# A change to a kernel

A Trainium2 kernel in raw Bass. Each change is traced through the code before it is run; then its result is given, and at the end why.

## The inputs

From the reference program:

~~~python
D_MODEL = 2048
BATCH = 1
SEQ = 256
DEPTH = 2
D_MIX = D_MODEL
HEAD_DIM = 128
N_HEADS_A = 8
N_HEADS_B = 8
D_A = N_HEADS_A * HEAD_DIM
D_B = N_HEADS_B * HEAD_DIM
IDX_HEADS = 16
IDX_DIM = 64
TOPK_MAX = 256
Q_BLOCK = 128
RET_CHUNK = 128
N_BUCKETS = 32
MAX_EXACT = 16
MAX_DISTANCE = 128
ROPE_BASE = 10000.0
EPS = 1e-6
IN_SIZES = (D_A, HEAD_DIM, HEAD_DIM, D_A, IDX_HEADS * IDX_DIM, IDX_DIM, IDX_HEADS, D_B, D_B, D_B, D_B)
N_IN = 2 * D_A + 2 * HEAD_DIM + IDX_HEADS * IDX_DIM + IDX_DIM + IDX_HEADS + 4 * D_B
DEPTH_2 = 1
PLE_DIM = 256
D_CONV = D_MODEL // 2
CONV_K = 3
D_REC = D_MODEL // 2
HG_HEAD_DIM = 128
HG_HEADS = D_REC // HG_HEAD_DIM
HG_VDIM = D_REC // HG_HEADS
CHUNK = 64
LB_FLOOR = 1e-30
IN_SPLITS = [D_CONV, D_CONV, D_CONV, D_CONV,
             D_REC, D_REC, D_REC, D_REC,
             D_MODEL, D_MODEL]
IN_COLS = sum(IN_SPLITS)
_drawn_inputs = setup_inputs
def setup_inputs(seed=0):
    out = dict(first_inputs(seed))
    for name, value in second_inputs(seed + 1).items():
        if name != "x":
            out[name + "_2"] = value
    return out
def setup_inputs(seed=0):
    import zlib
    import numpy as np
    out = dict(_drawn_inputs(seed))
    spreads = {}
    factors = {'q_norm_gain': 8.0,
     'k_norm_gain': 8.0,
     'ret_norm_gain': 4.968,
     'norm_mix_g_2': 4.236,
     'hg_norm_g_2': 64.0,
     'ple_norm_g_2': 64.0,
     'final_norm_g_2': 7.743,
     'p_2': 8.0,
     'w_ple_gate_2': 8.0,
     'w_ple_proj_2': 8.0}
    for name, (base, spread) in spreads.items():
        noise = np.random.default_rng([zlib.crc32(name.encode()), seed]).standard_normal(out[name].shape)
        drawn = base * np.exp(spread * noise) if base else spread * noise
        out[name] = __import__('jax').numpy.asarray(drawn.astype(out[name].dtype))
    for name, factor in factors.items():
        out[name] = (out[name] * factor).astype(out[name].dtype)
    return out
~~~

## The kernel

This version passes the check below. Parts that the changes do not touch are left out, as marked.

~~~python
from contextlib import ExitStack, contextmanager
import math
import numpy as np
import concourse.bass as bass
from concourse import mybir
F32 = mybir.dt.float32
F32R = mybir.dt.float32r
I32 = mybir.dt.int32
U8 = mybir.dt.uint8
ALU = mybir.AluOpType
ACT = mybir.ActivationFunctionType
AX = mybir.AxisListType.X
ds = bass.ds
P = 128
D = 2048
S = 256
M = S // P
KT = D // P
DEPTH = 2
HD = 128
NH = 8
# ... lines 22 to 24 left out
NB = 32
# ... lines 26 to 28 left out
CH = 512
# ... lines 30 to 40 left out
N_IN = GB + DA
NCH = N_IN // CH
# ... lines 43 to 45 left out
C_MASK = C_ID + P
C_INV = C_MASK + 2 * P
# ... lines 48 to 50 left out
C_EPS = C_B + NB
C_HPI = C_EPS + 1
C_PW = C_HPI + 1
C_N = C_PW + 2
V1 = {"b_mod": (0, 96), "norm_gain": (96, 32)}
V2, _at = {}, 0
for _n, _k in (("c", 16), ("norm_mix_g_2", 16), ("hg_norm_g_2", 8), ("ple_norm_g_2", 16), ("conv_w_2", 24),
               ("lb_param_2", 8), ("ret_norm_gain", 16), ("q_norm_gain", 2), ("k_norm_gain", 2)):
    V2[_n] = (_at, _k)
# ... lines 60 to 66 stand in the diff
def constants():
    k = np.zeros((P, C_N), np.float32)
    k[:, C_ID:C_ID + P] = np.eye(P)
    r = np.arange(P)
    k[:, C_MASK:C_MASK + P] = (r[None, :] >= r[:, None])
    k[:, C_MASK + P:C_MASK + 2 * P] = 1.0
    half = HD // 2
    k[:, C_INV:C_INV + half] = np.float32(10000.0) ** (-np.arange(half, dtype=np.float32) / np.float32(half))
    lg = np.log1p(-np.exp2(-5.0 - np.arange(NH)))
# ... lines 76 to 90 left out
class Seen:
    def __init__(self, eng, sem, start=0):
        self.eng, self.sem, self.n, self.i, self.per, self.base = eng, sem, start, None, 0, 0
    def next(self, more=1):
        self.n += more
        return self.n + self.base if self.i is None else self.i * self.per + (self.base + self.n)
    def skip(self, n):
        self.n += n
    def ahead(self, n):
        v = self.next(n)
        self.n -= n
        return v
# ... lines 103 to 113 left out
def build(nc, x, c, positions, rel_bias, norm_gain, w_mod, b_mod, w_in, q_norm_gain, k_norm_gain, ret_norm_gain,
# ... lines 115 to 117 left out
    with ctx:
        def sb(name, shape, dt=F32):
            return ctx.enter_context(nc.sbuf_tensor(name, shape, dt))
        def sem(name):
            return ctx.enter_context(nc.semaphore(name))
        xres = sb("xres", [P, M, D])
        ht_hi = sb("ht_hi", [P, KT, S], F32R)
        ht_lo = sb("ht_lo", [P, KT, S], F32R)
        proj = sb("proj", [P, M, 8192])
# ... lines 127 to 130 left out
        kst = sb("kst", [P, C_N])
        lvm = sb("lvm", [P, 5, P], U8)
        vcol = sb("vcol", [P, P + NV2])
        modc = sb("modc", [P, DEPTH * 48])
        acol = sb("acol", [P, DEPTH * KT])
        lbc = sb("lbc", [P, 3 * NH])
        cs = proj[:, 1, N_IN + 384:N_IN + 640].rearrange("p (a m d) -> p a m d", a=2, m=M)
# ... lines 138 to 140 left out
        st = sb("st", [P, 64])
# ... lines 142 to 146 left out
        eps = kst[:, C_EPS:C_EPS + 1]
# ... lines 148 to 158 left out
        pcol = proj[:, 1, 2562:2564]
        ang = proj[:, 1, 2564:2692].rearrange("p (m d) -> p m d", m=M)
        ang_n = proj[:, 1, 2692:2820].rearrange("p (m d) -> p m d", m=M)
        lb_t = proj[:, 1, 2820:2836].rearrange("p (a h) -> p a h", a=2)
        def one(ap, k):
            return ap[:, k:k + 1]
        def v1(n, i=0, k=1):
            return vcol[:, V1[n][0] + i:V1[n][0] + i + k]
        def v2(n, i=0, k=1):
            return vcol[:, P + V2[n][0] + i:P + V2[n][0] + i + k]
        bias = scr[:, 0:3072].rearrange("p (h k) -> p h k", h=NH)
# ... lines 170 to 200 left out
        def of_layer(l):
            return lambda k: (one(acol, l * KT + k), one(modc, l * 48 + k))
        def of_outputs(l):
            return lambda k: (None if k < NH else v2("ret_norm_gain", l * NH + k - NH), None)
        acc = ctx.enter_context(nc.psum_tensor("acc", [P, 2, M, CH], F32))
# ... lines 206 to 209 left out
        s_x = sem("s_x")
# ... lines 211 to 220 left out
        acc_taken = sem("acc_taken")
        dve_link = sem("dve_link")
        dve_passed = sem("dve_passed")
        act_link = sem("act_link")
        pool_link = sem("pool_link")
# ... lines 226 to 231 stand in the diff
        gate_bc = sem("gate_bc")
        onehot_ready = sem("onehot_ready")
        bias_product_ready = sem("bias_product_ready")
# ... lines 235 to 240 stand in the diff
        turned = sem("turned")
        turn_hi = sem("turn_hi")
        turn_lo = sem("turn_lo")
        proj_ready = sem("proj_ready")
        x_ready = sem("x_ready")
# ... lines 246 to 270 left out
        rot_done = sem("rot_done")
# ... lines 272 to 282 left out
        lb_exp = sem("lb_exp")
# ... lines 284 to 310 left out
        fin_g = sem("fin_g")
        fin_ready = sem("fin_ready")
        s_out = sem("s_out")
        x_rows = x[0].rearrange("(m p) d -> p m d", p=P)
        out_rows = out[0].rearrange("(m p) d -> p m d", p=P)
# ... lines 316 to 327 left out
        REC, GATES, CONV = 4096, 8192, 0
# ... lines 329 to 331 left out
        def _(sp):
            free = Seen(sp, raw_read)
            sp.dma_start(vcol[0:96, 0:P], b_mod.rearrange("l (k p) -> (l k) p", p=P)).then_inc(s_vec, 16)
            sp.dma_start(vcol[96:128, 0:P], norm_gain.rearrange("l (k p) -> (l k) p", p=P)).then_inc(s_vec, 16)
            for name, ap in (("c", c), ("norm_mix_g_2", norm_mix_g_2), ("hg_norm_g_2", hg_norm_g_2),
# ... lines 337 to 340 left out
                sp.dma_start(xn[o:o + k, 0, 0, :], ap.rearrange("l (k p) -> (l k) p", p=P)).then_inc(s_vec, 16)
            o, k = V2["conv_w_2"]
            sp.dma_start(xn[o:o + k, 0, 0, :], conv_w_2[0].rearrange("t (k p) -> (t k) p", p=P)).then_inc(s_vec, 16)
            sp.dma_start(kst[:, :], consts).then_inc(s_const, 16)
            sp.dma_start(scr[:, 5376:6016], levels.rearrange("p n t -> p (n t)")).then_inc(s_const, 16)
            def pieces(src, col, n, width=CH, kts=4):
                for j in range(RAW):
                    sp.wait_ge(raw_read, free.next(2))
                    sp.dma_start(raw[:, j, 0:kts, 0:width], src(j, col, width)).then_inc(raw_landed[j], 16)
            def with_mod(src, col, mod, mod_col):
                for j in range(4):
                    for n, (w, at) in enumerate(((src, col), (mod, mod_col))):
                        slot = (2 * j + n) % RAW
                        sp.wait_ge(raw_read, free.next(2))
                        sp.dma_start(raw[:, slot, :, :], w(j, at, CH)).then_inc(raw_landed[slot], 16)
# ... lines 356 to 377 left out
            for col, n in W2_PARTS:
                with loop(sp, n, {free: 8}) as i:
                    pieces(full(wi2), col + i * CH, CH)
            with loop(sp, 4, {free: 8}) as i:
                pieces(two, i * CH, CH)
            with loop(sp, 4, {free: 8}) as i:
                pieces(full(wo2), i * CH, CH)
            with loop(sp, 4, {free: 8}) as i:
                pieces(full(wg2), i * CH, CH)
# ... lines 387 to 395 stand in the diff
            pe.sem_inc(turned, 2)
            pe.sem_inc(mod_summed, 2)
            pe.sem_inc(qn_turned, 2)
# ... lines 399 to 401 left out
            taken = Seen(pe, acc_taken)
            t_in, t_lo = Seen(pe, turn_in), Seen(pe, turn_lo)
            def gemm(turns, halves, group, width=CH, side=None, side_per=None, mods=0, drain=True,
                     turning=None):
# ... lines 406 to 412 left out
                def body(t, first):
                    for x, (slot, kts) in enumerate(halves):
                        buf = x // group % 2
                        if turning is not None and first and x < 8:
# ... lines 417 to 420 left out
                            if x == 7:
                                pe.wait_ge(turn_lo, t_lo.ahead(2))
                        if x % group == 0:
                            pe.wait_ge(acc_taken, taken.next())
# ... lines 425 to 441 left out
                if drain:
                    pe.wait_ge(acc_taken, taken.ahead(2))
# ... lines 444 to 469 left out
            m_taken = Seen(pe, mod_taken)
            def mod_sums(b):
                pe.wait_ge(mod_taken, m_taken.next())
# ... lines 473 to 500 left out
            def index_start(t, x, first):
                if x == 12:
                    pe.wait_ge(acc_taken, taken.ahead(1))
# ... lines 504 to 524 left out
            def heads(t, x, first):
                if first and x == 0:
                    pe.wait_ge(kt_ready, ktt.next())
                    pe.wait_ge(mod_taken, m_taken.ahead(1))
# ... lines 529 to 552 left out
            def retention(l, u):
                p, n = u // 6, u % 6
                for b in range(2):
                    h = 2 * p + b
                    if n == 0:
                        pe.wait_ge(rot_done, rd.next())
# ... lines 559 to 563 left out
                    if n == 2:
                        if p == 0:
                            pe.wait_ge(y_ready, yr.ahead(2))
# ... lines 567 to 571 left out
                    if n == 4:
                        pe.wait_ge(rst_ready, rs.next())
                        pe.wait_ge(acc_taken, 2 + (NCH + 1 + 4) * l + (12 if p < 2 else 13))
                        v = [proj[:, m, VB + h * HD:VB + (h + 1) * HD] for m in range(M)]
                        pe.matmul(sps[:, b, 0:P], rst[:, b, 0:P], v[0], start=True, stop=True)
                        pe.matmul(sps[:, b, P:S], rst[:, b, P:S], v[0], start=True, stop=False)
# ... lines 578 to 583 stand in the diff
                gemm(1, chunk_halves(2), 8, mods=2 * (l == 0), side=sparse_keys, drain=False)
                gemm(2, chunk_halves(2), 8, side=heads, side_per={a: 4 for a in (qn, qtr, prb, ptr, yr)}, drain=False)
                gemm(1, chunk_halves(2), 8, side=lambda t, x, first: retention(l, x), drain=False)
                gemm(1, chunk_halves(1), 8, width=TAIL, side=lambda t, x, first: retention(l, 16 + x), drain=False)
                pe.wait_ge(mod_taken, m_taken.ahead(1))
                pe.wait_ge(acc_taken, taken.ahead(2))
                pe.transpose(tps[0:KT, 0, 0:P], modc[:, l * 48 + 32:l * 48 + 48], ident).then_inc(gate_turned, 1)
                pe.wait_ge(gate_rows, gt.next())
                pe.wait_ge(ret_taken, rt.ahead(2))
# ... lines 593 to 655 left out
            pe.wait_ge(cv_y, cy.ahead(2))
# ... lines 657 to 661 left out
            pe.wait_ge(turn_lo, t_lo.ahead(2))
            gemm(1, [(j, (0, 1)) for j in range(4)], 1)
        @block.scalar
        def _(act):
            act.sem_inc(acc_taken, 2)
# ... lines 667 to 672 left out
            act.dma_start(xres[:, :, :], x_rows).then_inc(s_x, 16)
# ... lines 674 to 677 left out
            def link(ins):
                ins.then_inc(act_link, 1)
                act.wait_ge(act_link, linked.next())
            linked = Seen(act, act_link)
            def split(turns, nh, group, width=CH, halves=2, evac=None, side=None, side_per=None, mods=0,
                      prior=None, flush=True, turning=None, scales=None):
                gb = nh // group
                def take(g, b):
                    act.wait_ge(split_used, results.next(group))
                    evac(g, b)
                def body(t, first):
                    for x in range(nh):
                        j = x // halves % RAW
                        if x // 8 < mods:
                            j = 2 * j % RAW
                            if x % halves == 0:
                                landed[j + 1].skip(16)
                        if x % halves == 0:
                            act.wait_ge(raw_landed[j], landed[j].next(16))
                        act.wait_ge(split_used, slot_free.next())
                        act.activation(w_hi[:, x % SPL, :, 0:width],
                                       raw[:, j, 2 * (x % halves):2 * (x % halves) + 2, 0:width],
                                       ACT.Copy).then_inc(hi_ready, 1)
                        if turning is not None and first and turning <= 2 * x < 16:
                            for k in (2 * x, 2 * x + 1):
                                turn_tile(k, *(scales(k) if scales else (None, None)))
                        if x % group == min(3, group - 1):
                            g = x // group - 1
                            if evac and not (first and x < group):
                                take(t * gb + g, g % 2)
                            if first and x < group and prior:
                                at, n = prior
                                act.wait_ge(split_used, results.next(8))
                                at(n, n % 2)
                        if side:
                            side(t, x, first)
                body(0, True)
                if turns > 1:
                    per = {slot_free: nh, results: nh if evac else 0, **(side_per or {})}
                    per.update({s: 16 * nh // (RAW * halves) + 16 * mods for s in landed})
                    with loop(act, turns - 1, per) as i:
                        body(i + 1, False)
                if not evac:
                    results.skip(turns * nh)
                elif flush:
                    take(turns * gb - 1, (turns * gb - 1) % 2)
            def turn_tile(k, scale, bias):
                act.wait_ge(turned, t_out.next())
                kw = {n: v for n, v in (("scale", scale), ("bias", bias)) if v is not None}
# ... lines 727 to 746 stand in the diff
                    act.wait_ge(onehot_ready, oh.next())
                if h % 4 == 0:
                    act.wait_ge(bias_added, added.next())
                r = act.activation(btmp[:, h // 4, h % 4, :], onehot[:, ds(bucket_at, 1), :].rearrange("p a k -> p (a k)"),
                                   ACT.Copy, scale=rbt[:, ds(bucket_at * NH + h, 1)])
                if h % 4 == 3:
                    r.then_inc(bias_product_ready, 1)
            act.wait_ge(s_rb, 16)
# ... lines 755 to 760 stand in the diff
            rr, ktn, qtn, dr = (Seen(act, s) for s in (sums_ready, k_turned, qi_turned, dots_ready))
            qnt, mx, pbt = Seen(act, qn_turned, 2), Seen(act, max_ready), Seen(act, probs_turned)
            rqt_t, rout, rvar = Seen(act, rqk_turned), Seen(act, ret_out), Seen(act, ret_var)
            gtu, grd, gout = Seen(act, gate_turned), Seen(act, gate_rows), Seen(act, gate_out)
            def bias_done():
                act.wait_ge(bias_added, 2 + 2 * NB)
            def to_proj(width=CH, func=ACT.Copy, base=0, step=CH, wait=None):
                def evac(g, b):
                    if wait:
                        wait()
                    act.activation(proj[:, :, ds(base + g * step, width)], acc[:, b, :, 0:width], func)\
# ... lines 772 to 782 stand in the diff
                        if x >= 8:
                            bias_beside(B_FIRST, B_A, x - 8, 24)
                def index_keys(t, x, first):
                    if l == 0:
                        bias_beside(B_FIRST, B_A, 8 + x, 24)
# ... lines 788 to 804 left out
                def norms(t, x, first):
# ... lines 806 to 809 left out
                    if x == 4 or x == 13:
                        a, z = (4, 9) if x == 4 else (0, 4)
                        act.wait_ge(sums_ready, rr.next())
                        act.activation(st[:, 24:42].rearrange("p (m h) -> p m h", m=M)[:, :, a:z],
                                       st[:, 4:22].rearrange("p (m h) -> p m h", m=M)[:, :, a:z],
                                       ACT.Sqrt, bias=eps, scale=1.0 / HD).then_inc(root_ready, 1)
                    if x == 8:
                        act.wait_ge(acc_taken, first_acc + 5)
                        act.activation(proj[:, :, GA:GA + DA], proj[:, :, GA:GA + DA], ACT.Silu).then_inc(ga_ready, 1)
                    if x == 14:
                        act.wait_ge(k_turned, ktn.next())
                        act.activation(ktile, tps[:, 0, S:2 * S], ACT.Copy, scale=v2("k_norm_gain", l)).then_inc(kt_ready, 1)
# ... lines 822 to 825 left out
                def heads(t, x, first):
# ... lines 827 to 834 left out
                    if n == 7:
                        for b in range(2):
                            act.wait_ge(max_ready, mx.next())
                            act.activation(lg[:, b, 0:P], lg[:, b, 0:P], ACT.Exp, bias=st[:, 44 + 2 * b:45 + 2 * b],
                                           accum_out=st[:, 48 + 2 * b:49 + 2 * b])
                            act.activation(lg[:, b, P:384], lg[:, b, P:384], ACT.Exp, bias=st[:, 45 + 2 * b:46 + 2 * b],
                                           accum_out=st[:, 49 + 2 * b:50 + 2 * b]).then_inc(probs_ready, 1)
                def retention(u):
# ... lines 843 to 847 left out
                    if u % 6 == 2 and u >= 8:
                        for b in range(2):
                            act.wait_ge(ret_out, rout.next())
                            for m in range(M):
                                q = C_QG + m * NH + 2 * (u // 6 - 1) + b
                                r = act.activation(ro[:, b, m, :], sps[:, b, m * P:(m + 1) * P], ACT.Copy,
                                                   scale=kst[:, q:q + 1])
                            r.then_inc(ret_taken, 1)
                    if u % 6 == 3 and u >= 9:
                        act.wait_ge(ret_var, rvar.next())
                        act.activation(st[:, 0:4], mv[:, :, 1], ACT.Sqrt, bias=eps).then_inc(ret_root, 1)
# ... lines 859 to 864 stand in the diff
                split(1, 16, 8, evac=ends, mods=2 * (l == 0), side=norms, prior=(down2, 1), flush=False)
                split(2, 16, 8, evac=up8, side=heads, side_per={qnt: 4, mx: 4, pbt: 4}, prior=(ends, 1), flush=False)
                probs_columns()
                split(1, 16, 8, evac=up12, side=lambda t, x, first: retention(x), prior=(up8, 3), flush=False)
                split(1, 8, 8, width=TAIL, evac=to_proj(TAIL, base=NCH * CH), side=lambda t, x, first: retention(16 + x),
# ... lines 870 to 873 left out
                act.activation(ttmp[0:KT, 0:P], tps[0:KT, 0, 0:P], ACT.Copy).then_inc(gate_rows, 1)
                act.wait_ge(gate_rows, grd.next())
                act.dma_start(gates[l * KT:(l + 1) * KT, :], ttmp[0:KT, 0:P]).then_inc(gate_out, 16)
                act.wait_ge(acc_taken, first_acc + NCH + 1)
                act.activation(proj[:, :, GB:GB + DA], proj[:, :, GB:GB + DA], ACT.Silu).then_inc(ga_ready, 1)
                def gate_rows_in(t, x, first):
                    if first and x == 4:
                        act.wait_ge(gate_out, gout.next(16))
# ... lines 882 to 889 stand in the diff
                act.wait_ge(hg_a, hga.next())
                act.activation(hax, tps[:, 0, 0:P], ACT.Copy).then_inc(hg_axr, 1)
            def hgrn_squares():
                act.wait_ge(hg_o, hgo.next())
                for m in range(M):
                    act.activation(hy[:, m, :], tps[:, 1, S + m * P:S + (m + 1) * P], ACT.Square,
                                   scale=HD ** -0.5, accum_out=st[:, m:m + 1]).then_inc(hg_ss, 1)
# ... lines 897 to 915 left out
            ngroups = 2 + DEPTH * (NCH + 1 + 4)
            for col, n in W2_PARTS:
                if col == CONV:
                    def evac(g, b):
                        act.activation(cg2[:, :, ds(g * CH, CH)], acc[:, b, :, :], ACT.Copy).then_inc(acc_taken, 1)
                else:
                    evac = to_proj(func=ACT.Sigmoid if col == GATES else ACT.Copy, base=4096 if col == GATES else 0)
# ... lines 923 to 926 left out
                else:
                    split(n // 2, 16, 8, evac=evac, turning=0 if col == REC else None,
                          scales=lambda k: (v2("norm_mix_g_2", k), None))
                ngroups += n
                if col == REC:
                    act.wait_ge(acc_taken, ngroups)
                    act.activation(proj[:, :, 0:1024], proj[:, :, 0:1024], ACT.Silu).then_inc(ga_ready, 1)
                    act.activation(proj[:, :, 3072:4096], proj[:, :, 3072:4096], ACT.Silu).then_inc(ga_ready, 1)
            act.wait_ge(acc_taken, ngroups)
# ... lines 936 to 946 left out
            split(4, 8, 4, turning=NH, scales=lambda k: (v2("hg_norm_g_2", k - NH), None))
            def last_inputs(t, x, first):
                if first and x == 8:
                    act.dma_start(proj[:, :, 6144:6400], p_2[0, 0].rearrange("(m p) d -> p m d", p=P))\
# ... lines 951 to 967 stand in the diff
            dve.sem_inc(mod_taken, 1)
            dve.sem_inc(turn_lo, 2)
            dve.sem_inc(dots_used, 2)
# ... lines 971 to 976 left out
            linked = Seen(dve, dve_link)
            def link(ins):
                ins.then_inc(dve_link, 1)
                dve.wait_ge(dve_link, linked.next())
# ... lines 981 to 983 left out
            def split(turns, nh, group, width=CH, halves=2, evac=None, side=None, side_per=None, mods=0,
# ... lines 985 to 989 left out
                def body(t, first):
                    for x in range(nh):
# ... lines 992 to 995 left out
                        dve.tensor_tensor(w_lo[:, x % SPL, :, 0:width],
                                          raw[:, j, 2 * (x % halves):2 * (x % halves) + 2, 0:width],
                                          w_hi[:, x % SPL, :, 0:width].bitcast(F32), ALU.subtract).then_inc(raw_read, 1)
# ... lines 999 to 1034 left out
            def turn_tile(k, scale, bias):
# ... lines 1036 to 1041 left out
                elif scale is not None:
                    r = dve.scalar_tensor_tensor(o, tps[:, b, 0:S], scale, h, ALU.mult, ALU.subtract)
                else:
                    r = dve.tensor_tensor(o, tps[:, b, 0:S], h, ALU.subtract)
                if bias is None:
                    t_lo.skip(1)
                r.then_inc(turn_lo, 1)
            dve.wait_ge(s_pos, 48)
            dve.wait_ge(s_const, 32)
            dve.tensor_copy(lvm[:, :, :], scr[:, 5376:6016].rearrange("p (n t) -> p n t", t=P))
# ... lines 1052 to 1072 stand in the diff
            link(dve.tensor_scalar(bucket, rel, 0.0, float(EXACT), ALU.max, ALU.min))
            for j in range(1, NB - EXACT):
                thr = math.ceil(EXACT * (MAXD / EXACT) ** (j / (NB - EXACT)))
                link(dve.scalar_tensor_tensor(bucket, rel, float(thr), bucket, ALU.is_ge, ALU.add))
# ... lines 1077 to 1089 stand in the diff
            mod_at = [8]
            def mod_piece(b, q, slot):
                if q == 0:
                    dve.wait_ge(mod_summed, m_free.next())
                dve.wait_ge(raw_landed[slot], m_land[slot].next(16))
                for u in range(2):
                    if q or u:
                        dve.wait_ge(raw_read, own.ahead(0))
                    for e in range(2):
# ... lines 1099 to 1101 left out
                        else:
                            r = dve.scalar_tensor_tensor(macc[:, b, e, :], raw[:, slot, 2 * u + e, :], v2("c", kt),
                                                         macc[:, b, e, :], ALU.mult, ALU.add)
                    r.then_inc(raw_read, 1)
                    own.skip(1)
            def mod_take(cm):
                dve.wait_ge(mod_summed, m_sum.next())
# ... lines 1109 to 1143 stand in the diff
                        dve.wait_ge(dots_used, du.next())
                        for m in range(M):
                            o = slice(0, P) if m == 0 else slice(P, 384)
                            w = WI + 2 * k + e
                            r = dve.scalar_tensor_tensor(idx[:, o], sps[:, e, o], proj[:, m, w:w + 1], idx[:, o],
                                                         ALU.mult, ALU.add)
                        r.then_inc(dots_used, 1)
                def index(t, x, first):
                    if x == 4:
                        dve.wait_ge(acc_taken, accs.next(3))
# ... lines 1154 to 1165 left out
                def scales(a, z):
                    dve.wait_ge(root_ready, root.next())
                    dve.reciprocal(st[:, 4:22].rearrange("p (m h) -> p m h", m=M)[:, :, a:z],
                                   st[:, 24:42].rearrange("p (m h) -> p m h", m=M)[:, :, a:z]).then_inc(rstd_ready, 1)
                tiles = [idx[:, 0:P], idx[:, P:384]]
                def norms_and_selection(t, x, first):
                    if x == 0 or x == 2:
                        index_sum(6 + x // 2)
                    if x == 2:
                        dve.wait_ge(dots_used, du.ahead(1))
                        dve.sem_inc(idx_ready, 1)
                    if x == 4:
                        dve.wait_ge(acc_taken, accs.next(3))
# ... lines 1179 to 1191 left out
                    if x == 13:
                        dve.wait_ge(acc_taken, accs.next())
# ... lines 1194 to 1219 left out
                def retention(u):
# ... lines 1221 to 1238 left out
                    if u % 6 == 4 and u >= 10:
                        dve.wait_ge(ret_root, rrt.next())
                        link(dve.reciprocal(st[:, 4:8], st[:, 0:4]))
                        for n in range(4):
                            col = VB + (2 * (u // 6 - 1) + n // 2) * HD
# ... lines 1244 to 1251 stand in the diff
                split(1, 16, 8, mods=mods, side=norms_and_selection, prior_mod=l == 0, keep_mod=l == 0)
                dve.wait_ge(ga_ready, gar.next())
                split(2, 16, 8, side=heads, side_per={sc: 4, lbr: 4, prb: 4, ho: 4, linked: 8}, prior_mod=l == 0)
                outputs(GA + 2 * HD)
                split(1, 16, 8, side=lambda t, x, first: retention(x))
                split(1, 8, 8, width=TAIL, side=lambda t, x, first: retention(16 + x))
# ... lines 1258 to 1261 left out
                def gated(g, b):
                    dve.wait_ge(gate_bc, 16 * (l + 1))
                    dve.wait_ge(x_ready, xfree.next())
                    dve.tensor_tensor(proj[:, 1, b * 1024:(b + 1) * 1024].rearrange("p (m n) -> p m n", m=M),
                                      acc[:, b, :, :],
                                      proj[:, 0, ds(g * CH, CH)].unsqueeze(1).broadcast_to([P, M, CH]),
                                      ALU.mult).then_inc(acc_taken, 1)
# ... lines 1269 to 1322 left out
            for col, n in W2_PARTS:
# ... lines 1324 to 1331 left out
                else:
                    split(n // 2, 16, 8, turning=0 if col == REC else None,
                          scales=lambda k: (v2("norm_mix_g_2", k), None))
# ... lines 1335 to 1337 left out
            with loop(dve, 4, {cuu: 2, chh: 2, cll: 2, linked: 6}) as i:
# ... lines 1339 to 1348 left out
                for b in range(2):
                    dve.wait_ge(cv_hi, chh.next())
                    at = ds(2 * i + b, 1)
                    dve.tensor_tensor(ht_lo[:, at, :].rearrange("p a t -> p (a t)"), ct[:, b, :],
                                      ht_hi[:, at, :].rearrange("p a t -> p (a t)").bitcast(F32),
                                      ALU.subtract).then_inc(cv_lo, 1)
            def merge(g, b):
                gt = proj[:, :, ds(4096 + b * 2048 + (g - b) * (CH // 2), CH)]
                dve.tensor_tensor(gt, acc[:, b, :, :], gt, ALU.mult).then_inc(acc_taken, 1)
            split(4, 8, 4, evac=merge, turning=NH, scales=lambda k: (v2("hg_norm_g_2", k - NH), None))
            def add_x(g, b):
                xs = xres[:, :, ds(g * CH, CH)]
                dve.tensor_tensor(xs, acc[:, b, :, :], xs, ALU.add).then_inc(acc_taken, 1)
            split(2, 16, 8, evac=add_x, turning=0)
            row_scale()
            accs.skip(8 + 4)
# ... lines 1365 to 1376 stand in the diff
                                         ALU.mult, ALU.mult).then_inc(fin_ready, 1)
        @block.gpsimd
        def _(pool):
            pool.sem_inc(x_ready, 2)
            pool.sem_inc(bias_added, 2)
            linked = Seen(pool, pool_link)
            def link(ins):
                ins.then_inc(pool_link, 1)
                pool.wait_ge(pool_link, linked.next())
            prod, badd = Seen(pool, bias_product_ready), Seen(pool, bias_added)
            def bias_sum(n):
                with loop(pool, n, {prod: 2, badd: 2}):
                    for b in range(2):
# ... lines 1390 to 1392 left out
                        pool.tensor_tensor(o, o, btmp[:, b, :, :], ALU.add).then_inc(bias_added, 1)
# ... lines 1394 to 1396 left out
            rstd, accs = Seen(pool, rstd_ready), Seen(pool, acc_taken, 2)
# ... lines 1398 to 1416 left out
            xs = Seen(pool, acc_taken, 2)
            for l in range(DEPTH):
                pool.wait_ge(rstd_ready, rstd.next())
# ... lines 1420 to 1422 left out
                pool.wait_ge(acc_taken, accs.next(3))
                pool.wait_ge(turned, xfree.ahead(2))
# ... lines 1425 to 1431 left out
                pool.wait_ge(acc_taken, accs.next(3))
                pool.wait_ge(rstd_ready, rstd.next())
# ... lines 1434 to 1440 left out
                pool.wait_ge(acc_taken, accs.next())
                pool.wait_ge(rstd_ready, rstd.next())
                pool.wait_ge(mb_ready, mbr.next(2))
                pool.wait_ge(k_turned, ktn.next(2))
                if l == 0:
                    pool.wait_ge(mod_taken, 1 + 16)
                with loop(pool, 2, {qnf: 4, lbf: 4}) as i:
                    for n in range(4):
                        h, b = i * -4 + (4 + n), n % 2
                        pool.wait_ge(qn_turned, qnf.next())
                        pool.tensor_tensor(xn[:, b, :, :], proj[:, :, ds(i * (-4 * HD) + (QA + (4 + n) * HD), HD)],
                                           rs9[:, :, ds(h, 1)].broadcast_to([P, M, HD]), ALU.mult).then_inc(qn_ready, 1)
                        pool.wait_ge(logits_ready, lbf.next())
                        pool.tensor_tensor(lb_s[:, b, :], bias[:, ds(h, 1), :].rearrange("p a k -> p (a k)"), mb,
                                           ALU.add).then_inc(lb_ready, 1)
                pool.wait_ge(qn_turned, qnf.ahead(2))
                pool.wait_ge(acc_taken, accs.next(4))
# ... lines 1458 to 1461 left out
                with loop(pool, 4, {linked: 2, rdone: 2}) as i:
                    for b in range(2):
# ... lines 1464 to 1471 left out
                        pool.tensor_tensor(x2, t4[2], t4[3], ALU.add).then_inc(rot_done, 1)
                        pool.wait_ge(rot_done, rdone.next())
# ... lines 1474 to 1477 left out
                pool.wait_ge(acc_taken, accs.next(4))
                turn(NH // 2, lambda o, k: pool.tensor_tensor(o, proj[:, :, ds(VB + k * P, P)], proj[:, :, ds(GB + k * P, P)],
                                                              ALU.mult))
                for g in range(4):
                    pool.wait_ge(acc_taken, accs.next())
                    b = g % 2
                    t = xres[:, :, g * CH:(g + 1) * CH]
                    pool.tensor_tensor(t, t, proj[:, 1, b * 1024:(b + 1) * 1024].rearrange("p (m n) -> p m n", m=M),
                                       ALU.add).then_inc(x_ready, 1)
            pool.wait_ge(rstd_ready, rstd.next())
# ... lines 1488 to 1490 left out
            pool.wait_ge(ga_ready, 2 * DEPTH + 2)
            def hgrn_scale():
                pool.wait_ge(hg_ss, hss.next(2))
                link(pool.tensor_tensor(st[:, 2:4], st[:, 0:2], eps.broadcast_to([P, M]), ALU.add))
                pool.tensor_tensor(st[:, 4:6], st[:, 2:4], kst[:, C_PW:C_PW + 2], ALU.pow).then_inc(hg_rstd, 1)
            def hgrn(g, first):
                pool.wait_ge(hg_turned, hin.next())
                pool.tensor_copy(xn[:, 0, :, :], proj[:, :, ds(g * HD, HD)])
                pool.tensor_copy(xn[:, 1, :, :], proj[:, :, ds(1024 + g * HD, HD)]).then_inc(hg_in, 1)
# ... lines 1500 to 1502 left out
                pool.tensor_tensor(wk[:, LEVELS, 0:P], hb[:, P - 1:P].broadcast_to([P, P]), hb[:, 0:P],
                                   ALU.subtract).then_inc(hg_d1, 1)
# ... lines 1505 to 1550 left out
~~~

## The check

Each version is built for the chip and then run in the instruction-level simulator with its race detector on. The run must end, and the outputs must be finite and agree with the reference within bounds. A version can fail by a data race, a semaphore race, a deadlock, NaN or inf, wrong values, a read of memory that it has not written, or a refusal by the build. The simulator fills memory that was never written with NaN and refuses most reads of bytes that still belong to an earlier tile.

## Change 1, to the kernel above

~~~diff
--- before.py
+++ after.py
@@ -60,7 +60,7 @@
     _at += _k
 NV2 = _at
 LEVELS = 7
-B_FIRST, B_A, B_B = 14, 9, 6
+B_FIRST, B_A, B_B = 13, 10, 6
 B_C = NB - B_FIRST - B_A - B_B
 RAW = 4
 SPL = 4
@@ -226,6 +226,7 @@
         pool_passed = sem("pool_passed")
         mod_summed = sem("mod_summed")
         mod_taken = sem("mod_taken")
+        scale_ready = sem("scale_ready")
         gate_turned = sem("gate_turned")
         gate_rows = sem("gate_rows")
         gate_out = sem("gate_out")
@@ -235,6 +236,8 @@
         bias_added = sem("bias_added")
         rot_ready = sem("rot_ready")
         sums_ready = sem("sums_ready")
+        squares_ready = sem("squares_ready")
+        row_summed = sem("row_summed")
         root_ready = sem("root_ready")
         rstd_ready = sem("rstd_ready")
         turn_in = sem("turn_in")
@@ -387,9 +390,10 @@
             for j in range(RAW):
                 sp.wait_ge(raw_read, free.next(2))
                 sp.dma_start(raw[:, j, 0:2, :], wp2[:, :, j * CH:(j + 1) * CH]).then_inc(raw_landed[j], 16)
-            sp.wait_ge(fin_ready, 2)
-            sp.dma_start(out_rows, proj[:, :, 0:D]).then_inc(s_out, 16)
-            sp.wait_ge(s_out, 16)
+            for m in range(M):
+                sp.wait_ge(fin_ready, m + 1)
+                sp.dma_start(out_rows[:, m, :], proj[:, m, 0:D]).then_inc(s_out, 16)
+            sp.wait_ge(s_out, 16 * M)
         @block.tensor
         def _(pe):
             pe.sem_inc(split_used, SPL)
@@ -578,6 +582,7 @@
                         pe.matmul(sps[:, b, P:S], rst[:, b, S:S + P], v[1], start=False,
                                   stop=True).then_inc(ret_out, 1)
             for l in range(DEPTH):
+                pe.wait_ge(mod_taken, m_taken.ahead(1))
                 gemm(1, chunk_halves(2), 8, mods=2, turning=0)
                 gemm(1, chunk_halves(2), 8, mods=2, side=index_start, drain=False)
                 gemm(1, chunk_halves(2), 8, mods=2 * (l == 0), side=index, drain=False)
@@ -727,20 +732,23 @@
                 act.activation(ht_hi[:, k, :], tps[:, k % 2, 0:S], ACT.Copy if bias is None else ACT.Identity,
                                **kw).then_inc(turn_hi, 1)
             xr = Seen(act, x_ready, 2)
-            def row_sums(n_x):
+            rsum = Seen(act, row_summed)
+            def row_squares(g, at):
                 for m in range(M):
-                    act.activation(proj[:, m, 0:D], xres[:, m, :], ACT.Square, accum_out=st[:, m:m + 1])\
-                       .then_inc(act_link, 1)
-                act.wait_ge(act_link, linked.next(2))
+                    act.activation(proj[:, m, at + g * CH:at + (g + 1) * CH], xres[:, m, g * CH:(g + 1) * CH], ACT.Square,
+                                   accum_out=st[:, 56 + 4 * m + g:57 + 4 * m + g]).then_inc(squares_ready, 1)
+            def row_root():
+                act.wait_ge(row_summed, rsum.next())
                 act.activation(st[:, 2:4], st[:, 0:2], ACT.Sqrt, bias=eps, scale=1.0 / D).then_inc(root_ready, 1)
             act.wait_ge(vec_turned, 1)
             link(act.activation(vcol[:, :], tps[:, 0, 0:P + NV2], ACT.Copy))
             act.activation(v2("c", 0, KT), v2("c", 0, KT), ACT.Silu).then_inc(vec_ready, 1)
-            act.wait_ge(rot_ready, 1)
-            act.activation(cs[:, 1, :, :], ang, ACT.Sin).then_inc(rot_done, 1)
-            act.activation(cs[:, 0, :, :], ang_n, ACT.Sin, bias=kst[:, C_HPI:C_HPI + 1]).then_inc(rot_done, 1)
             act.wait_ge(lb_stats, 1)
             act.activation(lb_t[:, 1, :], lb_t[:, 0, :], ACT.Exp).then_inc(lb_exp, 1)
+            act.wait_ge(s_x, 16)
+            for g in range(4):
+                row_squares(g, 0)
+            row_root()
             oh, added = Seen(act, onehot_ready), Seen(act, bias_added)
             def bias_product(bucket_at, h):
                 if h == 0:
@@ -755,6 +763,9 @@
             with loop(act, B_FIRST, {oh: 1, added: 2}) as i:
                 for h in range(NH):
                     bias_product(i, h)
+            act.wait_ge(rot_ready, 1)
+            act.activation(cs[:, 1, :, :], ang, ACT.Sin).then_inc(rot_done, 1)
+            act.activation(cs[:, 0, :, :], ang_n, ACT.Sin, bias=kst[:, C_HPI:C_HPI + 1]).then_inc(rot_done, 1)
             def bias_beside(first, n, x, steps):
                 for k in range(x * n * NH // steps, (x + 1) * n * NH // steps):
                     bias_product(first + k // NH, k % NH)
@@ -772,11 +783,11 @@
                        .then_inc(acc_taken, 1)
                 return evac
             for l in range(DEPTH):
-                if l == 0:
-                    act.wait_ge(s_x, 16)
-                else:
-                    act.wait_ge(x_ready, xr.next(4))
-                row_sums(l)
+                if l:
+                    for g in range(4):
+                        act.wait_ge(x_ready, xr.next())
+                        row_squares(g, D)
+                    row_root()
                 first_acc = 2 + (NCH + 1 + 4) * l
                 def bias_a1(t, x, first):
                     if l == 0:
@@ -859,6 +870,7 @@
                 down6, down4, down2 = (to_proj(base=a * CH, step=-CH) for a in (6, 4, 2))
                 ends = to_proj(base=0, step=7 * CH)
                 up8, up12 = to_proj(base=8 * CH, wait=bias_done if l == 0 else None), to_proj(base=12 * CH)
+                act.wait_ge(scale_ready, l + 1)
                 split(1, 16, 8, evac=down6, mods=2, side=bias_a1, flush=False, turning=0, scales=of_layer(l))
                 split(1, 16, 8, evac=down4, mods=2, side=index_keys, prior=(down6, 1), flush=False)
                 split(1, 16, 8, evac=down2, mods=2 * (l == 0), side=index, prior=(down4, 1), flush=False)
@@ -882,8 +894,10 @@
                         act.dma_start(proj[:, 0, 0:D], gates[l * KT:(l + 1) * KT, :].rearrange("k p -> (k p)")
                                       .partition_broadcast(P)).then_inc(gate_bc, 16)
                 split(2, 16, 8, mods=2 * (l == 0), side=gate_rows_in, turning=0, scales=of_outputs(l))
-            act.wait_ge(x_ready, xr.next(4))
-            row_sums(2)
+            for g in range(4):
+                act.wait_ge(x_ready, xr.next())
+                row_squares(g, D)
+            row_root()
             hgt, hgf, hgd1, hgd2, hga, hgo = (Seen(act, s) for s in (hg_turned, hg_f, hg_d1, hg_d2, hg_a, hg_o))
             hgt.skip(1)
             def hgrn_cross():
@@ -951,17 +965,18 @@
                        .then_inc(p_landed, 16)
                     act.dma_start(proj[:, 0, 4096:6144], final_norm_g_2.partition_broadcast(P)).then_inc(fin_g, 16)
             split(2, 16, 8, side=last_inputs, turning=0)
-            act.wait_ge(acc_taken, ngroups + 8 + 4)
-            row_sums(3)
+            for g in range(4):
+                act.wait_ge(acc_taken, ngroups + 8 + g + 1)
+                row_squares(g, D)
+            row_root()
             split(2, 16, 8, evac=to_proj(func=ACT.Sigmoid), turning=0, scales=lambda k: (v2("ple_norm_g_2", k), None))
             for k in range(2):
                 turn_tile(k, None, None)
-            split(1, 4, 1, halves=1, evac=to_proj(base=2048))
-            act.wait_ge(x_ready, 2 + 8 + 1)
-            for m in range(M):
-                act.activation(proj[:, m, 0:D], xres[:, m, :], ACT.Square, accum_out=st[:, m:m + 1]).then_inc(act_link, 1)
-            act.wait_ge(act_link, linked.next(2))
-            act.activation(st[:, 2:4], st[:, 0:2], ACT.Sqrt, bias=eps, scale=1.0 / D).then_inc(root_ready, 1)
+            split(1, 4, 1, halves=1)
+            for g in range(4):
+                act.wait_ge(x_ready, 2 + 8 + g + 1)
+                row_squares(g, D)
+            row_root()
         @block.vector
         def _(dve):
             dve.sem_inc(raw_read, 8)
@@ -1052,21 +1067,6 @@
             dve.tensor_copy(prow, prow_i)
             link(dve.tensor_copy(pcol, pcol_i))
             for m in range(M):
-                r = dve.tensor_scalar(ang[:, m, :], kst[:, C_INV:C_INV + HD // 2], pcol[:, m:m + 1], None, ALU.mult)
-            link(r)
-            big = 1.5 * 2 ** 23
-            link(dve.tensor_scalar(ang_n, ang, 1.0 / (2 * math.pi), big, ALU.mult, ALU.add))
-            link(dve.tensor_scalar(ang_n, ang_n, -big, None, ALU.add))
-            c1 = 6.28125
-            c2 = float(np.float32(2 * math.pi - c1).view(np.uint32) & np.uint32(0xfffff000))
-            c2 = float(np.uint32(np.float32(2 * math.pi - c1).view(np.uint32) & np.uint32(0xfffff000)).view(np.float32))
-            c3 = 2 * math.pi - c1 - c2
-            for cc in (c1, c2, c3):
-                link(dve.scalar_tensor_tensor(ang, ang_n, -cc, ang, ALU.mult, ALU.add))
-            link(dve.tensor_scalar(ang, ang, 3.1415925, -3.1415925, ALU.min, ALU.max))
-            link(dve.tensor_scalar(ang_n, ang, -1.0, None, ALU.mult))
-            dve.tensor_tensor(ang_n, ang, ang_n, ALU.min).then_inc(rot_ready, 1)
-            for m in range(M):
                 o = slice(0, P) if m == 0 else slice(P, 384)
                 r = dve.tensor_scalar(rel[:, o], prow[:, 0:(m + 1) * P], pcol[:, m:m + 1], -1.0, ALU.subtract, ALU.mult)
             link(r)
@@ -1077,13 +1077,6 @@
             dve.wait_ge(vec_ready, 1)
             lp = v2("lb_param_2", 0, NH)
             dve.tensor_tensor(lb_t[:, 0, :], lp, lp, ALU.subtract).then_inc(lb_stats, 1)
-            dve.wait_ge(lb_exp, 1)
-            link(dve.reciprocal(lb_t[:, 0, :], lb_t[:, 1, :]))
-            link(dve.tensor_tensor(lb_t[:, 0, :], lb_t[:, 0, :], lb_t[:, 1, :], ALU.mult))
-            link(dve.tensor_tensor(lb_t[:, 1, :], lb_t[:, 0, :], lb_t[:, 0, :], ALU.subtract))
-            link(dve.tensor_scalar(lb_t[:, 1, :], lb_t[:, 1, :], 0.0, 1.0 - 1e-6, ALU.max, ALU.min))
-            dve.tensor_scalar(lbc[:, 0:NH], lb_t[:, 1, :], -1.0, 1.0, ALU.mult, ALU.add)
-            link(dve.tensor_scalar(lbc[:, NH:2 * NH], lb_t[:, 1, :], 1e-30, None, ALU.max))
             m_free, m_sum = Seen(dve, mod_summed), Seen(dve, mod_summed, 2)
             m_land = [Seen(dve, s) for s in raw_landed]
             own = Seen(dve, raw_read, 8)
@@ -1109,35 +1102,70 @@
                 dve.tensor_tensor(modc[:, ds(cm * 4, 4)], tps[:, 1, 0:4], vcol[:, ds(V1["b_mod"][0] + cm * 4, 4)],
                                   ALU.add).then_inc(mod_taken, 1)
             def onehots(first):
-                for k in range(4):
+                for k in range(2):
                     dve.tensor_tensor(onehot[:, ds(first + k, 1), :].rearrange("p a k -> p (a k)"), bucket,
                                       kst[:, ds(C_B + first + k, 1)].broadcast_to([P, 384]), ALU.is_equal)\
                        .then_inc(onehot_ready, 1)
+            root, accs = Seen(dve, root_ready), Seen(dve, acc_taken, 2)
+            sqr = Seen(dve, squares_ready)
+            def row_scale():
+                dve.wait_ge(squares_ready, sqr.next(8))
+                dve.tensor_reduce(st[:, 0:2], st[:, 56:64].rearrange("p (m g) -> p m g", m=M), AX, ALU.add)\
+                   .then_inc(row_summed, 1)
+                dve.wait_ge(root_ready, root.next())
+                dve.reciprocal(st[:, 22:24], st[:, 2:4]).then_inc(rstd_ready, 1)
+            def angles():
+                for m in range(M):
+                    r = dve.tensor_scalar(ang[:, m, :], kst[:, C_INV:C_INV + HD // 2], pcol[:, m:m + 1], None, ALU.mult)
+                link(r)
+                big = 1.5 * 2 ** 23
+                link(dve.tensor_scalar(ang_n, ang, 1.0 / (2 * math.pi), big, ALU.mult, ALU.add))
+                link(dve.tensor_scalar(ang_n, ang_n, -big, None, ALU.add))
+                c1 = 6.28125
+                c2 = float(np.float32(2 * math.pi - c1).view(np.uint32) & np.uint32(0xfffff000))
+                c2 = float(np.uint32(np.float32(2 * math.pi - c1).view(np.uint32) & np.uint32(0xfffff000)).view(np.float32))
+                c3 = 2 * math.pi - c1 - c2
+                for cc in (c1, c2, c3):
+                    link(dve.scalar_tensor_tensor(ang, ang_n, -cc, ang, ALU.mult, ALU.add))
+                link(dve.tensor_scalar(ang, ang, 3.1415925, -3.1415925, ALU.min, ALU.max))
+                link(dve.tensor_scalar(ang_n, ang, -1.0, None, ALU.mult))
+                dve.tensor_tensor(ang_n, ang, ang_n, ALU.min).then_inc(rot_ready, 1)
+            def lower_bound():
+                dve.wait_ge(lb_exp, 1)
+                link(dve.reciprocal(lb_t[:, 0, :], lb_t[:, 1, :]))
+                link(dve.tensor_tensor(lb_t[:, 0, :], lb_t[:, 0, :], lb_t[:, 1, :], ALU.mult))
+                link(dve.tensor_tensor(lb_t[:, 1, :], lb_t[:, 0, :], lb_t[:, 0, :], ALU.subtract))
+                link(dve.tensor_scalar(lb_t[:, 1, :], lb_t[:, 1, :], 0.0, 1.0 - 1e-6, ALU.max, ALU.min))
+                dve.tensor_scalar(lbc[:, 0:NH], lb_t[:, 1, :], -1.0, 1.0, ALU.mult, ALU.add)
+                link(dve.tensor_scalar(lbc[:, NH:2 * NH], lb_t[:, 1, :], 1e-30, None, ALU.max))
             def mod_turn(i, first):
                 for b in range(2):
                     for q in range(4):
                         mod_piece(b, q, q)
                         if q == 1 and not (first and b == 0):
                             mod_take(2 * i + b - 1)
-                    onehots(i * 8 + 4 * b)
+                    onehots(i * 4 + 2 * b)
+                    if first and b == 0:
+                        lower_bound()
+                    if first and b == 1:
+                        angles()
+                        row_scale()
             mod_turn(0, True)
             with loop(dve, 3, {m_free: 2, m_sum: 2, own: 16, **{s: 32 for s in m_land}}) as i:
                 mod_turn(i + 1, False)
             mod_take(7)
-            root, accs = Seen(dve, root_ready), Seen(dve, acc_taken, 2)
             rl, sc, lbr, prb, ho = (Seen(dve, s) for s in (relu_ready, scores_ready, lb_ready, probs_ready, heads_out))
             du, rsr, rtk, rrt = Seen(dve, dots_used, 1), Seen(dve, rs_ready), Seen(dve, ret_taken, 2), Seen(dve, ret_root)
             gar, xfree, mbr = Seen(dve, ga_ready), Seen(dve, x_ready), Seen(dve, idx_causal)
             mbd = Seen(dve, mb_ready)
-            def row_scale():
-                dve.wait_ge(root_ready, root.next())
-                dve.reciprocal(st[:, 22:24], st[:, 2:4]).then_inc(rstd_ready, 1)
             mtk = Seen(dve, mod_taken, 1)
             for l in range(DEPTH):
                 dve.wait_ge(mod_taken, mtk.next(8 if l == 0 else 12))
-                link(dve.scalar_tensor_tensor(acol[:, l * KT:(l + 1) * KT], modc[:, l * 48 + KT:l * 48 + 2 * KT], 1.0,
-                                              v1("norm_gain", l * KT, KT), ALU.add, ALU.mult))
-                row_scale()
+                dve.scalar_tensor_tensor(acol[:, l * KT:(l + 1) * KT], modc[:, l * 48 + KT:l * 48 + 2 * KT], 1.0,
+                                         v1("norm_gain", l * KT, KT), ALU.add, ALU.mult).then_inc(scale_ready, 1)
+                dve.wait_ge(scale_ready, l + 1)
+                if l:
+                    row_scale()
                 def index_sum(k):
                     for e in range(2):
                         dve.wait_ge(relu_ready, rl.next())
@@ -1244,8 +1272,11 @@
                             r = dve.tensor_scalar(proj[:, n % 2, col:col + HD], ro[:, n // 2, n % 2, :], mv[:, n, 0:1],
                                                   st[:, 4 + n:5 + n], ALU.subtract, ALU.mult)
                         r.then_inc(yb_ready, 2)
+                def last_onehots(t, x, first):
+                    if l == 0 and x >= 8:
+                        onehots(NB // 2 + 2 * (x - 8))
                 mods = 2 * (l == 0)
-                split(1, 16, 8, mods=2, keep_mod=True, turning=0, scales=of_layer(l))
+                split(1, 16, 8, mods=2, keep_mod=True, side=last_onehots, turning=0, scales=of_layer(l))
                 split(1, 16, 8, mods=2, prior_mod=True, keep_mod=True)
                 link(dve.memset(idx, 0.0))
                 split(1, 16, 8, mods=mods, side=index, prior_mod=True, keep_mod=l == 0)
@@ -1365,12 +1396,17 @@
             split(2, 16, 8, turning=0, scales=lambda k: (v2("ple_norm_g_2", k), None))
             for k in range(2):
                 turn_tile(k, None, None)
-            split(1, 4, 1, halves=1)
-            dve.wait_ge(acc_taken, accs.next(8))
-            link(dve.tensor_tensor(proj[:, :, 0:D], proj[:, :, 0:D], proj[:, :, D:2 * D], ALU.mult))
-            dve.tensor_tensor(xres[:, :, :], xres[:, :, :], proj[:, :, 0:D], ALU.add).then_inc(x_ready, 1)
-            dve.wait_ge(root_ready, root.next())
-            link(dve.reciprocal(st[:, 22:24], st[:, 2:4]))
+            dve.wait_ge(acc_taken, accs.next(4))
+            def embedding(g, b):
+                e = proj[:, :, g * CH:(g + 1) * CH]
+                ins = dve.tensor_tensor(e, acc[:, b, :, :], e, ALU.mult)
+                ins.then_inc(acc_taken, 1)
+                dve.wait_ge(acc_taken, accs.next())
+                xs = xres[:, :, g * CH:(g + 1) * CH]
+                dve.tensor_tensor(xs, xs, e, ALU.add).then_inc(x_ready, 1)
+            split(1, 4, 1, halves=1, evac=embedding)
+            row_scale()
+            dve.wait_ge(rstd_ready, 4 + 2 * DEPTH)
             dve.wait_ge(fin_g, 16)
             for m in range(M):
                 dve.scalar_tensor_tensor(proj[:, m, 0:D], xres[:, m, :], st[:, 22 + m:23 + m], proj[:, 0, 4096:6144],
~~~

### Trace

1. Hunks in order.
 - `B_FIRST, B_A`: 14, 9 become 13, 10.
 - New semaphores: `scale_ready`, `squares_ready`, `row_summed`.
 - SP stores the output per `m`, on `fin_ready` and `s_out`.
 - PE gains a `mod_taken` wait at each layer's top.
 - ACT: `row_sums` becomes `row_squares` (proj scratch, st 56:64) plus `row_root`; layer 0's squares move before the bias loop and the Sin pair behind it.
 - ACT waits on `scale_ready`; later row sums go per column group.
 - The last ACT split loses its evacuation.
 - DVE: angles and lower bound move into `mod_turn`; onehots are spread out; `row_scale` reduces st 56:64 into st 0:2.
 - `scale_ready` replaces a link; `last_onehots` is added.
 - DVE evacuates the last product, calls `row_scale()`, and waits `rstd_ready` at `4 + 2 * DEPTH`.

2. Bias bucket counts. `B_C` is 32-13-10-6 = 3, and was 32-14-9-6 = 3. `bias_beside` for B_A covers 24 steps with 80 products; its last trip ends at 24*80//24 = 80. Buckets 13 to 22 follow 0 to 12 with no gap.

3. Are all 32 onehots made, and in time? `mod_turn(i)` calls `onehots(i*4 + 2*b)`, two each: 0-3, 4-7, 8-11, 12-15. `last_onehots` gives 16+2*(x-8) for x = 8..15, so 16,17 up to 30,31. ACT's first loop needs bucket 12, made in turn 3. ACT's A1 work reaches buckets 13 to about 16 by x=15: at x=15, steps 0..7 cover 26 products, so buckets 13..16. Bucket 16 is made by DVE at x=8. DVE at x=8 needs `w_hi` for x=8, which ACT issues before its own side work at x=8, whose products are still in bucket 13. No cycle is formed.

4. Can startup deadlock? ACT runs `vec_ready`, waits `lb_stats`, raises `lb_exp`, waits `s_x`, does 8 squares, then waits `row_summed`. DVE raises `lb_stats` before `mod_turn`, takes `lb_exp` in `lower_bound()`, runs `angles()`, then `row_scale` waits `squares_ready` 8. ACT has supplied those without needing the angles. DVE raises `row_summed`, ACT raises `root_ready`, DVE finishes. ACT's `rot_ready` wait follows the 13-bucket loop, which DVE feeds independently. Forward progress holds.

5. Does early `row_squares(g, 0)` overwrite the DVE startup scratch? It writes proj columns 0:2048. The printed pcol, ang, ang_n and lb_t occupy 2562:2836 of m=1. The places of prow, rel and bucket are in left-out lines; nothing printed puts them in 0:2048.

6. Later scratch at D: columns 2048:4096. For layer 1 the first square waits `x_ready`. That follows Pool's add, DVE's `gated`, and PE's group, which needs all turned tiles, so the old projection columns have been read. `gated` still uses proj m=1 0:2048 and the gates m=0 0:2048, disjoint from D:2D. Xres reads cover only group g, already added.

7. Reuse of st 56:64 and st 0:2. `row_root` waits `row_summed`, which comes from a reduction that waits all eight `squares_ready`. The next squares on ACT come after that wait. The dropped `act_link` waits are replaced by this chain: `row_summed` proves the squares complete. The cumulative values are 8, 16, 24, 32, 40 for five uses.

8. `scale_ready`: one increment per layer, waited at `l + 1` by ACT and DVE before use of acol. PE's added `mod_taken` wait is `ahead`, and DVE's `mod_take(7)` precedes the layer. In layer 1 the same counter has, but for its last take, already been reached by layer 0's take waits, and DVE raises it for that take at the end of layer 0's last split. This gate closes.

9. SP's output: `fin_ready` m+1 comes from DVE writes in m order; each increment sits on the write of proj[:, m, 0:D]. The final wait is 32 for two DMAs, the full count that the Trainium skill's DMA page on bandwidth and descriptors requires.

10. Last product. DVE waits `accs.next(4)` for ACT's four sigmoid groups, then each `embedding` increments `acc_taken` and waits its own value before the add reads `e`. `x_ready` goes to 11..14, matching ACT's `2 + 8 + g + 1`. ACT squares go to D:2D, while `e` is in 0:D and the gain in 4096:6144.

11. The final scale. Before, the statistic was closed by `link(dve.reciprocal(st[:, 22:24], st[:, 2:4]))`. Now `row_scale` ends in `dve.reciprocal(...).then_inc(rstd_ready, 1)`, followed by `dve.wait_ge(rstd_ready, 4 + 2 * DEPTH)`, which is 8. Does 8 include the last increment?
 - Row scales: layer 0 (in `mod_turn`), layer 1, before the second block, after `add_x`, and final: 5. The third call is in a left-out line, but ACT's matching `row_root()` and Pool's `rstd_ready` wait after the layers both need it.
 - Per-layer `scales`: the calls are left out, but ACT raises `root_ready` at x = 4 and x = 13, and Pool waits `rstd.next()` three times per layer: one row scale and two `scales`. That gives 4.
 - Total before the final call: 4 + 4 = 8. The final reciprocal makes it 9.

12. The wait at 8 is therefore already satisfied by the increment of the fourth row scale. Does anything else close the gap? `fin_g` comes from a DMA issued much earlier. The next DVE instruction reads `st[:, 22 + m:23 + m]` as its pointer scalar directly behind the reciprocal that writes it. The Trainium skill's VectorE perf-modes page states that the pipeline drain does not make a same-engine read-after-write safe, and that a [P,1] statistic used as the next scalar operand is read stale. No semaphore orders write and read.

13. Weighing. The st 22:24 read-after-write on DVE is unordered on every schedule, since the threshold is one short. Nothing traced earlier deadlocks or is refused. A stale scale could also give wrong values, but the race detector meets the unordered pair at the read. The forecast is a data race in the final normalisation.

Verdict before the run: it fails with a data race (chance of passing: 6 in 100).

### Result

The version failed with a data race.

~~~text
RaceCondition: Single-core race (core 0)
READ(st) without proper synchronization with prior op WRITE(st) which is DVE instruction #1934, but this READ is only synchronized with DVE instructions through #1933.
Prior Instruction I-15330 : DVE Reciprocal wait:S[root_ready]>=9 out=[dt.float32@st_set+22:[[64, 128], [1, 2]]] in=[dt.float32@st_set+2:[[64, 128], [1, 2]]]  update:S[rstd_ready]++1
Current Instruction I-15333 : DVE TensorScalarPtr wait:S[fin_g]>=16 out=[dt.float32@proj_set:[[16384, 128], [1, 2048]]] in=[dt.float32@xres_set:[[4096, 128], [1, 2048]], dt.float32@st_set+22:[[64, 128], [1, 1]], dt.float32@proj_set+4096:[[16384, 128], [1, 2048]]] op0=AluOpType.mult reverse0=False op1=AluOpType.mult reverse1=False apply_transpose=False is_tensor_scalar_addr=False is_scalar_tensor_tensor=True is_tensor_tensor_scan=False negate_second_output=False  update:S[fin_ready]++1
~~~

## Trying a fix

Step 12 found this fault: DVE instruction #1934 is the final `dve.reciprocal`, its `root_ready` wait of 9 confirms step 11's count, and the unsynchronized read is `st[:, 22 + m:23 + m]`. The repair makes the existing `rstd_ready` wait include that ninth increment.

~~~diff
--- before.py
+++ after.py
@@ -1407,5 +1407,5 @@
             split(1, 4, 1, halves=1, evac=embedding)
             row_scale()
-            dve.wait_ge(rstd_ready, 4 + 2 * DEPTH)
+            dve.wait_ge(rstd_ready, 5 + 2 * DEPTH)
             dve.wait_ge(fin_g, 16)
             for m in range(M):
~~~

The wait becomes 9, which only the final reciprocal's increment can complete, so both reads of `st` follow its write. Five row scales and four calls of `scales` supply exactly 9, so a deadlock is unlikely. The waits on `squares_ready` and `x_ready` also order the embedding's additions to `xres` before the final scale. What remains is a fault in left-out lines or wrong values that the race hid. Chance of passing: 92 in 100.

The patched version passed the check.

The pass confirms that a wait of 9 orders the final scale behind the reciprocal, in the simulator; the patched version was not run on a chip. The patch cures the fault with one changed threshold and takes back no part of the change. The forecast's four calls of `scales` stand in left-out lines, so that count is an inference, which the message and the pass support.

## Why change 1 failed

A wait for at least a count orders a read behind a write only if the count cannot be met without that write's increment, or without one that is itself ordered after the write. The old code wrapped the reciprocal in `link`, which waited on its own increment. The Trainium skill's page on VectorE perf modes measured a stale [P,1] statistic after `tensor_reduce` with no semaphore between the two instructions. A chip would likely use the previous row scale for `m = 0` here too (not run). For `m = 1` the scale of `m = 0` stands in between, and one intervening DVE instruction removed the stale read in that measurement.

The trace in hindsight. The forecast was right. Steps 11 and 12 decided it, and both hold.

The result settles step 11's inference about the row scale in a left-out line, since the message shows the ninth `root_ready`. Step 5 rested on unprinted places of `prow`, `rel` and `bucket`. In step 8, "already been reached by layer 0's take waits" rested on left-out lines of the `mod_taken` count; the pass of the patched version reports no fault in either, in the simulator only.

To carry over. When a linked instruction is replaced by a helper that raises a shared counter, count every earlier increment and check that the following wait includes the helper's own, because a threshold one short can be met without it and does not order that write.
